# A change to a kernel

A Trainium2 kernel in raw Bass. Each change is traced through the code before it is run; then its result is given, and at the end why.

## The inputs

From the reference program:

~~~python
D_MODEL = 2048
BATCH = 1
SEQ = 512
DEPTH = 1
DEC_BATCH = 8
DEC_SEQ = 1
PAST_LEN = 4096
PAGE_SIZE = 128
D_MIX = D_MODEL
D_RET = D_MIX // 2
D_ATT = D_MIX - D_RET
HEAD_DIM = 128
N_RET_HEADS = D_RET // HEAD_DIM
N_ATT_HEADS = D_ATT // HEAD_DIM
N_KV_HEADS = 2
N_GROUP = N_ATT_HEADS // N_KV_HEADS
D_KV = N_KV_HEADS * HEAD_DIM
N_IDX_HEADS = 16
D_IDX = 128
TOPK_MAX = 256
RET_CHUNK = 128
Q_BLOCK = 128
ROPE_BASE = 10000.0
NORM_EPS = 1e-6
SPLITS = (D_RET, D_RET, D_RET, D_RET, D_ATT, D_KV, D_KV, D_ATT, N_IDX_HEADS * D_IDX, D_IDX, N_IDX_HEADS)
D_IN_PROJ = 4 * D_RET + 2 * D_ATT + 2 * D_KV + N_IDX_HEADS * D_IDX + D_IDX + N_IDX_HEADS
kernel_name = "hymba_retention_dsa_step"
_drawn_inputs = setup_inputs
def setup_inputs(seed: int = 0) -> dict:
    key = jax.random.key(seed)
    ks = jax.random.split(key, 12)
    n_pages = PAST_LEN // PAGE_SIZE
    n_used = DEC_BATCH * n_pages
    n_phys = n_used + (n_used + 3) // 4
    f32 = jnp.float32
    x_prompt = jax.random.normal(ks[0], (BATCH, SEQ, D_MODEL), f32)
    x_sample = jax.random.normal(ks[1], (DEC_BATCH, DEC_SEQ, D_MODEL), f32)
    cache_k = jax.random.normal(ks[2], (DEPTH, n_phys, PAGE_SIZE, N_KV_HEADS, HEAD_DIM), f32)
    cache_v = jax.random.normal(ks[3], (DEPTH, n_phys, PAGE_SIZE, N_KV_HEADS, HEAD_DIM), f32)
    cache_kidx = jax.random.normal(ks[4], (DEPTH, n_phys, PAGE_SIZE, D_IDX), f32)
    state_ret = jax.random.normal(ks[5], (DEPTH, DEC_BATCH, N_RET_HEADS, HEAD_DIM, HEAD_DIM), f32)
    page_table = jax.random.permutation(ks[6], n_phys)[:n_used].reshape(DEC_BATCH, n_pages).astype(jnp.int32)
    norm_g = 1.0 + 0.02 * jax.random.normal(ks[7], (DEPTH, D_MODEL), f32)
    w_in = jax.random.normal(ks[8], (DEPTH, D_MODEL, D_IN_PROJ), f32) * (D_MODEL ** -0.5)
    ret_norm_g = 1.0 + 0.02 * jax.random.normal(ks[9], (DEPTH, N_RET_HEADS, HEAD_DIM), f32)
    w_out = jax.random.normal(ks[10], (DEPTH, D_MIX, D_MODEL), f32) * (D_MIX ** -0.5)
    final_norm_g = 1.0 + 0.02 * jax.random.normal(ks[11], (D_MODEL,), f32)
    return {"x_prompt": x_prompt, "x_sample": x_sample, "cache_k": cache_k, "cache_v": cache_v,
            "cache_kidx": cache_kidx, "state_ret": state_ret, "page_table": page_table,
            "norm_g": norm_g, "w_in": w_in, "ret_norm_g": ret_norm_g, "w_out": w_out,
            "final_norm_g": final_norm_g}
def setup_inputs(seed=0):
    import zlib
    import numpy as np
    out = dict(_drawn_inputs(seed))
    spreads = {}
    factors = {}
    for name, (base, spread) in spreads.items():
        noise = np.random.default_rng([zlib.crc32(name.encode()), seed]).standard_normal(out[name].shape)
        drawn = base * np.exp(spread * noise) if base else spread * noise
        out[name] = __import__('jax').numpy.asarray(drawn.astype(out[name].dtype))
    for name, factor in factors.items():
        out[name] = (out[name] * factor).astype(out[name].dtype)
    return out
~~~

## The kernel

This version passes the check below. Parts that the changes do not touch are left out, as marked.

~~~python
import concourse.bass as bass
from concourse import mybir
from concourse.alu_op_type import AluOpType as ALU
from contextlib import ExitStack
F32 = mybir.dt.float32
F32R = mybir.dt.float32r
I32 = mybir.dt.int32
U32 = mybir.dt.uint32
ACT = mybir.ActivationFunctionType
AXX = mybir.AxisListType.X
P = 128
DM = 2048
T = 512
NS = 8
NT = T + NS
CUT = 2 * P
ARRIVAL = (0, 1, 4, 2, 3)
KT = DM // P
KC = KT // 2
# ... lines 20 to 22 left out
NIH = 16
# ... lines 24 to 28 left out
EPS = 1e-6
NEG = -1e30
TAKEN = -3e38
SCALE = P ** -0.5
NB_IN, NB = 35, 43
QT = T // P
SEG = {2: 0, 0: 384, 1: 512, 3: 768}
SEGW = 1280
LASTC = DM - 256
SEC = 4
# ... lines 39 to 42 left out
HP = 2
NKX = 9
NEWROW = float(1 << 22)
# ... lines 46 to 48 left out
def build(nc, x_prompt, x_sample, cache_k, cache_v, cache_kidx, state_ret, page_table, norm_g, w_in,
# ... lines 50 to 52 left out
    with ctx:
        def sb(name, shape, dt=F32):
            return ctx.enter_context(nc.sbuf_tensor(name, shape, dt))
        def sem(name):
            return ctx.enter_context(nc.semaphore(name))
        Hh = sb("Hh", [P, KT, NT], F32R)
        Hl = sb("Hl", [P, KT, NT], F32R)
        Wraw = sb("Wraw", [P, 2, KC, 256])
# ... lines 61 to 64 left out
        ident = sb("ident", [P, P])
# ... lines 66 to 73 left out
        pti = sb("pti", [NS * SEC, SPG], I32)
        ptf = sb("ptf", [NS * SEC, SPG + 1])
        posu = sb("posu", [P, 2 * NS], U32)
        rowf = sb("rowf", [P, 2 * NS])
        rowu = sb("rowu", [P, 2 * NS], U32)
        isnew = sb("isnew", [P, 2 * NS], I32)
# ... lines 80 to 85 stand in the diff
        ones = sb("ones", [1, P])
        base = nc.sbuf_base
        base = (base + 31) // 32 * 32
        room = nc.sbuf_usable_end - 32 - base
        at = {}
        def place(name, shape, dt, off):
# ... lines 92 to 102 left out
        xs0, o = place("xs0", [P, P], F32, o)
        gs0, o = place("gs0", [P, P], F32, o)
        same, o = place("same", [P, KT, NS], F32, o)
        same8, o = place("same8", [P, NS], F32, o)
# ... lines 107 to 123 left out
        wsT, o3 = place("wsT", [NS, 2, 4, 32], F32, o3)
# ... lines 125 to 162 left out
        OSn, o = place("OSn", [P, P], F32, o)
# ... lines 164 to 171 left out
        Y, o = place("Y", [P, QT, DM], F32, 0)
# ... lines 173 to 177 left out
        W0h = nc.alloc_sbuf_tensor_at("W0h", [P, KT, P + 2 * NIH], F32R, offset=mix_at)
        W0l = nc.alloc_sbuf_tensor_at("W0l", [P, KT, P], F32R, offset=mix_at + 4 * KT * 160)
        gb = nc.alloc_sbuf_tensor_at("gb", [P, DM], F32, offset=mix_at + 4 * KT * 288)
        grow = nc.alloc_sbuf_tensor_at("grow", [1, DM], F32, offset=mix_at + 4 * KT * 160)
        bank = [ctx.enter_context(nc.psum_tensor(f"bank{i}", [P, 512], F32)) for i in range(8)]
# ... lines 183 to 192 left out
        x_in = [sem(f"x_in{i}") for i in range(5)]
        gs_in = sem("sample_gains_in"); same_ready = sem("same_ready"); sum_mm = sem("sample_sum_mm"); nch = sem("norm_chain"); rstd = sem("rstd_ready"); gb_copied = sem("gain_rows_copied")
        x_sq = sem("x_sq"); st4_set = sem("st4_set"); g_tr = sem("g_tr"); g_row = sem("gain_row_in"); ones_set = sem("ones_set"); g_mm = sem("gain_rows_mm"); x_norm = sem("x_norm"); x_tr = sem("x_tr")
        h_hi = sem("h_hi"); h_lo = sem("h_lo")
        w_in_sem = [sem("w_landed0"), sem("w_landed1")]
        w_hi = sem("w_hi"); w_lo = sem("w_lo"); a_used = sem("chunk_a_used")
        acc_done = sem("acc_done"); acc_free = sem("acc_free")
# ... lines 200 to 204 left out
        pidx_ready = sem("pidx_ready"); kx_in = [sem(f"kx_in{i}") for i in range(NKX)]
        kx_tr = sem("kx_tr"); kt_ev = sem("kt_ev"); kq_mm = sem("kq_mm")
        sc_relu = sem("sc_relu"); sc_row = sem("sc_row"); sc_out = sem("sc_out"); bm_ready = sem("bm_ready")
        kv_tr = sem("kv_tr"); kv_ev = sem("kv_ev"); qb_ready = sem("qb_ready")
        al_mm = sem("al_mm"); al_bias = sem("al_bias"); al_max = sem("al_max"); al_exp = sem("al_exp")
        p_ready = sem("p_ready"); at_tr = sem("at_tr"); at_ev = sem("at_ev"); av_mm = sem("av_mm"); av_mix = sem("av_mix")
        rot_done = sem("rot_done")
        kn_tr = sem("kn_tr"); kn_ev = sem("kn_ev"); sT_mm = sem("sT_mm"); am_ready = sem("am_ready")
        vn_tr = sem("vn_tr"); vs_tr = sem("vs_tr"); vn_ev = sem("vn_ev"); vx_ready = sem("vx_ready"); u_mm = sem("u_mm"); s_ready = sem("s_ready")
        us_mm = sem("us_mm"); sn_ready = sem("sn_ready"); sp_in = sem("sp_in"); ro_mm = sem("ro_mm"); ro_stat = sem("ro_stat")
        ro_nrm = sem("ro_nrm"); os_ev = sem("os_ev"); rn_tr = sem("rn_tr"); rn_mix = sem("rn_mix"); ros_mm = sem("ros_mm")
        st_s_out = sem("st_s_out"); st_p_out = sem("st_p_out")
        gs_tr = sem("gs_tr"); gs_n = sem("gs_n")
        l1_done = sem("l1_done"); bn_done = sem("bn_done"); brow_ready = sem("brow_ready"); cand_in = sem("cand_in"); tab_out = sem("tab_out")
        s_pti = sem("s_pti"); sel_f = sem("sel_f"); sel_tr = sem("sel_tr"); posu_ready = sem("posu_ready")
        rowf_in = sem("rowf_in"); row_ready = sem("row_ready"); nkb_in = [sem("new_keys_in"), sem("new_values_in")]
        kg_in = sem("kg_in"); vg_in = sem("vg_in")
        kg_fix = sem("kg_fix"); vg_fix = sem("vg_fix"); sk_tr = sem("sk_tr"); sk_ev = sem("sk_ev"); sl_mm = sem("sl_mm")
# ... lines 223 to 229 stand in the diff
        wov = w_out[0].rearrange("(k p) c -> p k c", p=P)
        def pieces(n):
            if n == 0:
# ... lines 233 to 277 left out
        def _(sp):
            stores = [0]
            def store(dst, src, s=None):
                sp.dma_start(dst, src).then_inc(s or st_out, 16)
                if s is None:
                    stores[0] += 16
            def weights(n, a, step=None):
                v = step or Known(n)
                if n >= 1:
                    sp.wait_ge(w_lo, v(2, a - 1))
                src = wiv if n < NB_IN else wov
                k0 = ktile(n, a, 0)
                for dst, c, m in pieces(n):
                    columns = slice(c, c + m) if step is None else bass.ds(v(256, c - 256 * n), m)
                    sp.dma_start(Wraw[:, a, :, dst:dst + m], src[:, k0:k0 + KC, columns]).then_inc(w_in_sem[a], 16)
            def weight_loop(first, end):
                c = pieces(first)[0][1] - 256 * first
                with sp.Fori(first, end) as n:
                    step = Step(sp, n, (2, -1), (2, 0), (256, c))
                    weights(first, 0, step)
                    weights(first, 1, step)
            sp.dma_start(grow[:, :], norm_g).then_inc(g_row, 16)
            sp.dma_start(ident[:, :], c_ident).then_inc(s_ident, 16)
            sp.dma_start(gn[0:KT, :], norm_g[0].rearrange("(k p) -> k p", p=P)).then_inc(s_gin, 16)
# ... lines 302 to 307 stand in the diff
            sp.dma_start(rot[:, :, :], c_rot).then_inc(s_const, 16)
            sp.dma_start(ctri[:, :], c_bias).then_inc(s_const, 16)
            sp.dma_start(tri[:, :], c_tri).then_inc(s_const, 16)
            sp.dma_start(cols[:, :, :], c_cols).then_inc(s_const, 16)
            sp.dma_start(eye[:, :], c_eye).then_inc(s_const, 16)
            for s in range(SEC):
# ... lines 314 to 350 left out
            for h in range(NH):
# ... lines 352 to 363 left out
                if h == HP:
                    sp.wait_ge(row_ready, 1)
# ... lines 366 to 375 left out
            sp.wait_ge(gs_n, 2)
            sp.wait_ge(m_lo, KC)
            sp.wait_ge(m_lo2, KC)
            sp.dma_start(Y[:, :, :], x_prompt[0].rearrange("(t p) m -> p t m", p=P)).then_inc(y_res, 16)
# ... lines 380 to 391 stand in the diff
            sp.wait_ge(st_p_out, 16 * NH)
            sp.wait_ge(st_s_out, 16 * NH)
        @block.scalar
        def _(act):
            chain = [0]
            def link(ins):
                chain[0] += 1
                ins.then_inc(ach, 1)
                act.wait_ge(ach, chain[0])
            def hi(n, a, step=None):
                v = step or Known(n - 1)
                act.wait_ge(w_in_sem[a], v(16, landed(n) - 16 * (n - 1)))
                if n == 0:
                    nc.scalar.activation(W0h[:, KC * a:KC * a + KC, 0:P + NIH], Wraw[:, a, :, 0:P + NIH],
                                         ACT.Copy).then_inc(w_hi, 1)
                    return
                if n >= 2:
                    act.wait_ge(a_used, v(1, 0)) if a == 0 else act.wait_ge(acc_done, v(4, 4))
# ... lines 410 to 423 left out
            def evacuate(n, which=range(4)):
# ... lines 425 to 437 left out
                for place_ in which:
# ... lines 439 to 471 left out
                    else:
                        if place_ == 0 and n > NB_IN:
                            act.wait_ge(y_tr, 3 * (n - NB_IN))
                        ins = nc.scalar.activation(yT[:, t, s], src, ACT.Copy)
                    ins.then_inc(acc_free, 1)
            def squares(i, c):
                act.wait_ge(x_in[i], 16)
                if c:
                    act.wait_ge(x_sq, c)
                if i == QT:
                    nc.scalar.activation(junk[:, 0:P], xs0[:, :], ACT.Square, accum_out=xs2[:, 0:1]).then_inc(x_sq, 1)
                else:
                    nc.scalar.activation(junk[:, :], XT[:, i, :], ACT.Square,
                                         accum_out=st4[:, c:c + 1]).then_inc(x_sq, 1)
            def high(i):
                for g, v in enumerate(GROUPS[i]):
                    act.wait_ge(x_tr, v + 1)
# ... lines 489 to 502 stand in the diff
            squares(QT, 2)
            squares(2, 3)
            high(0)
            hi(0, 0)
            hi(0, 1)
            high(1)
# ... lines 509 to 519 left out
            nc.scalar.activation(kin[:, 0:QT, :].rearrange("p t d -> p (t d)"), bank[4][:, :], ACT.Copy).then_inc(ki_ev, 1)
# ... lines 521 to 523 left out
            nc.scalar.activation(wn[:, 1:QT, :], bank[6][:, NIH:NIH * QT].rearrange("p (t c) -> p t c", c=NIH),
                                 ACT.Copy, scale=NIH ** -0.5 * SCALE).then_inc(ki_ev, 1)
            act.wait_ge(ki_tr, 4)
            nc.scalar.activation(wn[0:NS, QT, :], bank[7][0:NS, 0:NIH], ACT.Copy,
                                 scale=NIH ** -0.5 * SCALE).then_inc(ki_ev, 1)
# ... lines 529 to 537 left out
            for t in range(1, QT):
                for h in range(NIH):
                    w = P * (t + 1)
                    act.wait_ge(si_mm, i + 1)
                    if i >= 2:
# ... lines 543 to 554 stand in the diff
                act.wait_ge(kx_tr, u + 1)
                if u >= 8:
                    act.wait_ge(kq_mm, (u - 8) // 4 + 1)
                nc.scalar.activation(kT[:, u % 8, :], bank[KB[u % 4]][:, :], ACT.Copy).then_inc(kt_ev, 1)
            def relu_group(G):
                act.wait_ge(kq_mm, G + 1)
                if G >= 2:
                    act.wait_ge(sc_row, G - 1)
                w = T if G < 16 else 2
                nc.scalar.activation((wiT, relu2)[G % 2][:, 0:w], bank[6 + G % 2][:, 0:w], ACT.Relu).then_inc(sc_relu, 1)
# ... lines 565 to 610 left out
            def attention(beta):
                h, what = (beta - 24) // 2, beta % 2
# ... lines 613 to 632 left out
            for h in range(NH):
# ... lines 634 to 653 left out
                nc.scalar.activation(kn[:, :, :].rearrange("p c d -> p (c d)"), bank[4][:, :], ACT.Copy,
                                     scale=cols[:, 1, h:h + 1]).then_inc(kn_ev, 1)
# ... lines 656 to 686 left out
            act.wait_ge(gs_n, 2)
            samples_high(0)
            def y_squares(k, which=range(5), step=None):
                v = step or Known(k + NB_IN + 1)
                c, k_ = bass.ds(v(256, -256 * (NB_IN + 1)), 256), v(1, -NB_IN - 1)
                for i in which:
                    r = rows(i)
                    act.wait_ge(y_add, v(3, i // 2 + 1 - 3 * (NB_IN + 1)))
                    nc.scalar.activation(mix[0:r, 4 + i, 0:256], Y[:, i, c] if i < QT else Ys[:, c], ACT.Square,
                                         accum_out=ysq[0:r, i, bass.ds(k_, 1)]).then_inc(y_sq, 1)
# ... lines 697 to 703 stand in the diff
            act.wait_ge(m_lo, KC)
            act.wait_ge(m_lo2, KC)
            with act.Fori(NB_IN + 1, NB - 1) as n:
                m = NB_IN + 1
                step = Step(act, n, (16, landed(m + 1) - 16 * m), (1, 0), (4, 1), (4, 2), (4, 3), (4, 4), (3, -3 * NB_IN),
# ... lines 709 to 721 left out
            nc.scalar.activation(Ys[:, LASTC // 2:LASTC], Ys[:, LASTC // 2:LASTC], ACT.Copy,
                                 scale=st4[0:NS, 44:45]).then_inc(fin_act, 1)
        @block.gpsimd
        def _(pool):
            def lo(n, a, step=None):
                v = step or Known(n)
                pool.wait_ge(w_hi, v(2, a + 1))
                nc.gpsimd.tensor_tensor(Wl[:, a, :, :], Wraw[:, a, :, :], Wh[:, a, :, :].bitcast(F32),
                                        ALU.subtract).then_inc(w_lo, 1)
# ... lines 731 to 736 left out
            def link(ins):
                chain[0] += 1
                ins.then_inc(nch, 1)
                pool.wait_ge(nch, chain[0])
            def norm_root(a, b):
                x, y, z = st4[:, a:b], xs2[:, 1:2], xs2[:, 2:3]
                g_ = nc.gpsimd
                link(g_.tensor_scalar(x, x, 1.0 / DM, EPS, ALU.mult, ALU.add))
                link(g_.tensor_scalar(y.bitcast(I32), x.bitcast(I32), -0.5, float(0x5f3759df), ALU.mult, ALU.add))
                for step in range(3):
                    link(g_.tensor_tensor(z, y, y, ALU.mult))
                    link(g_.tensor_tensor(z, z, x, ALU.mult))
                    link(g_.tensor_scalar(z, z, -0.5, 1.5, ALU.mult, ALU.add))
                    ins = g_.tensor_tensor(y if step < 2 else x, z, y, ALU.mult)
                    if step < 2:
                        link(ins)
# ... lines 753 to 760 stand in the diff
                k = slice(KC * a, KC * a + KC)
                nc.gpsimd.tensor_tensor(W0l[:, k, :], Wraw[:, a, :, 0:P], W0h[:, k, 0:P].bitcast(F32), ALU.subtract)
                nc.gpsimd.tensor_tensor(W0h[:, k, P + NIH:P + 2 * NIH], Wraw[:, a, :, P:P + NIH],
                                        W0h[:, k, P:P + NIH].bitcast(F32), ALU.subtract).then_inc(w_lo, 1)
# ... lines 765 to 785 left out
            def selected(buf, rows_of, j, landed_):
                for i in range(2):
                    for half in range(2):
# ... lines 789 to 796 stand in the diff
                pool.wait_ge(acc_free, 4 * (19 + 2 * h) + 2 * t + 2)
                nc.gpsimd.tensor_tensor(XS[:, t, :], XS[:, t, :], rot[:, 0, :], ALU.mult).then_inc(pch, 1)
                nc.gpsimd.tensor_tensor(XW[:, t, :], XW[:, t, :], rot[:, 1, :], ALU.mult).then_inc(pch, 1)
                pool.wait_ge(pch, 4 * h + 2 * t + 2)
                if h and t == 0:
                    pool.wait_ge(sT_mm, h)
                if h and t == 1:
                    pool.wait_ge(ro_mm, h)
                    pool.wait_ge(ros_mm, h)
                nc.gpsimd.tensor_tensor(kq[:, t, :], XS[:, t, 0:T], XW[:, t, 0:T], ALU.add).then_inc(rot_done, 1)
                if h == 0:
                    pool.wait_ge(pads_zero, 1)
                if t == 0:
                    nc.gpsimd.tensor_tensor(pads[:, 0, :].rearrange("p (g x) -> p g x", x=8)[:, 0:9:4, :],
                                            XS[:, 0, T:NT].unsqueeze(1).to_broadcast([P, 3, NS]),
                                            XW[:, 0, T:NT].unsqueeze(1).to_broadcast([P, 3, NS]), ALU.add).then_inc(kp_done, 1)
                else:
                    nc.gpsimd.tensor_tensor(QZ[:, :, 31:32], XS[:, 1, T:NT].unsqueeze(2), XW[:, 1, T:NT].unsqueeze(2),
                                            ALU.add).then_inc(qz_done, 1)
            for h in range(NH):
# ... lines 817 to 823 stand in the diff
                    new_keys(h - HP - 1)
# ... lines 825 to 841 stand in the diff
            def mix_low(half):
                for i in range(KC * half, KC * half + KC, 2):
                    k = ktile(NB_IN, half, i % KC)
                    pool.wait_ge(m_hi, i + 1)
                    nc.gpsimd.tensor_tensor(Hl[:, k, 0:T], mix[:, k, 0:T], Hh[:, k, 0:T].bitcast(F32),
# ... lines 847 to 851 left out
            def gain(v):
                c = bass.ds(v(256, -256 * 37), 256)
                pool.wait_ge(y_sq, v(5, 5 - 5 * 37))
                nc.gpsimd.tensor_tensor(Y[:, :, c], Y[:, :, c], gfb[:, c].unsqueeze(1).to_broadcast([P, QT, 256]),
                                        ALU.mult)
                nc.gpsimd.tensor_tensor(Ys[:, c], Ys[:, c], gfb[0:NS, c], ALU.mult).then_inc(y_gain, 1)
# ... lines 858 to 866 left out
        def _(dve):
            chain = [0]
            def link(ins):
                chain[0] += 1
                ins.then_inc(dch, 1)
                dve.wait_ge(dch, chain[0])
            v_ = nc.vector
            def rsqrt(x, done=None):
                r, w = x.shape
                y, z = rsq[0:r, 0, 0:w], rsq[0:r, 1, 0:w]
                link(v_.tensor_scalar(y.bitcast(I32), x.bitcast(I32), -0.5, float(0x5f3759df), ALU.mult, ALU.add))
                for step in range(3):
                    link(v_.tensor_tensor(z, y, y, ALU.mult))
                    link(v_.scalar_tensor_tensor(z, z, -0.5, x, ALU.mult, ALU.mult))
                    ins = v_.scalar_tensor_tensor(y if step < 2 else x, z, 1.5, y, ALU.add, ALU.mult)
                    if done and step == 2:
                        ins.then_inc(done, 1)
                    else:
                        link(ins)
            def scale(i, done):
                if done:
                    dve.wait_ge(rstd, done)
                if i == QT:
                    v_.scalar_tensor_tensor(xs0[:, :], xs0[:, :], st4[:, 2:3], gs0[:, :], ALU.mult, ALU.mult).then_inc(x_norm, 1)
                    return
                c = COLUMN[i]
                v_.scalar_tensor_tensor(XT[:, i, :], XT[:, i, :], st4[:, c:c + 1], gb[:, :],
                                        ALU.mult, ALU.mult).then_inc(x_norm, 1)
            def low(i):
                for g, v in enumerate(GROUPS[i]):
                    dve.wait_ge(h_hi, v + 1)
                    v_.tensor_tensor(h_tile(Hl, i, g), turned_tile(v), h_tile(Hh, i, g).bitcast(F32),
# ... lines 899 to 912 stand in the diff
            v_.tensor_scalar(st4[:, 1:2], st4[:, 1:2], 1.0 / DM, EPS, ALU.mult, ALU.add)
            dve.wait_ge(sum_mm, 1)
            link(v_.tensor_scalar(st4[:, 2:3], bank[3][:, 0:1], 1.0 / DM, EPS, ALU.mult, ALU.add))
            rsqrt(st4[:, 1:3])
            scale(1, 0)
            dve.wait_ge(gs_in, 16)
            scale(QT, 0)
# ... lines 920 to 929 stand in the diff
            dve.wait_ge(s_const, 80)
            dve.wait_ge(s_ptab, 16)
            dve.wait_ge(h_lo, 17)
            link(v_.tensor_tensor(ptm[:, :, :], ptb[:, :, :].rearrange("p b (s j) -> p (b s) j", s=SEC),
                                  cols[:, 7, :].unsqueeze(1).to_broadcast([P, NS * SEC, SPG]), ALU.mult))
            link(v_.tensor_reduce(pidf[:, :, :].rearrange("p b s -> p (b s)"), ptm[:, :, :], AXX, ALU.add))
            v_.tensor_scalar(pidx[:, :, :], pidf[:, :, :], float(RPP), cols[:, 5, 0:1], ALU.mult, ALU.add).then_inc(pidx_ready, 1)
# ... lines 937 to 939 left out
            dve.wait_ge(s_pti, 16 * SEC)
# ... lines 941 to 943 left out
            v_.tensor_copy(QS[:, :].rearrange("p (b x) -> p b x", x=32)[:, :, 0:NIH],
                           mix[:, :, T:NT].rearrange("p h b -> p b h")).then_inc(qs_ready, 1)
            dve.wait_ge(ki_ev, 4)
            v_.tensor_tensor(wsT[:, :, :, 0:NIH], wn[0:NS, QT, :].unsqueeze(1).unsqueeze(1).to_broadcast([NS, 2, 4, NIH]),
                             eye[0:NS, :].rearrange("b (g j) -> b g j", g=2).unsqueeze(3).to_broadcast([NS, 2, 4, NIH]),
                             ALU.mult).then_inc(ws_ready, 1)
            i = 0
            for t in range(1, QT):
                w = P * (t + 1)
# ... lines 953 to 959 stand in the diff
                    else:
                        v_.tensor_scalar(r, relu, wn[:, t, h:h + 1], None, ALU.mult).then_inc(si_acc, 1)
                    i += 1
            dve.wait_ge(si_acc, i)
# ... lines 964 to 988 left out
            def candidate_rows(k):
                bits = bterm[:, :].bitcast(U32)
                if k == 0:
                    link(v_.tensor_scalar(bits, besti[:, :], 7, None, ALU.logical_shift_right))
                elif k == 1:
                    link(v_.tensor_copy(bpage[:, :], bits))
                elif k == 2:
                    link(v_.tensor_scalar(bits, besti[:, :], P - 1, None, ALU.bitwise_and))
                elif k == 3:
                    link(v_.tensor_copy(brow[:, :], bits))
                elif k % 2 == 0:
                    j = (k - 4) // 2
                    link(v_.tensor_scalar(bterm[:, :], bpage[:, :], float(j), ptf[:, j:j + 1], ALU.is_equal, ALU.mult))
                elif k < ROWS - 1:
                    link(v_.tensor_tensor(brow[:, :], brow[:, :], bterm[:, :], ALU.add))
                else:
                    v_.tensor_tensor(brow[:, :], brow[:, :], bterm[:, :], ALU.add).then_inc(brow_ready, 1)
# ... lines 1006 to 1131 left out
            for h in range(NH):
# ... lines 1133 to 1166 left out
                v_.tensor_tensor(vx[:, :, :], vst[:, :].bitcast(F32).unsqueeze(1).to_broadcast([G3, NS, P]),
                                 eye[:, :].unsqueeze(2).to_broadcast([G3, NS, P]), ALU.mult).then_inc(vx_ready, 1)
                dve.wait_ge(sT_mm, h + 1)
                v_.scalar_tensor_tensor(am[:, :, :], bank[6][:, :].rearrange("p (c i) -> p c i", c=4), cols[:, 0, h:h + 1],
                                        tri[:, :].unsqueeze(1).to_broadcast([P, 4, P]), ALU.mult, ALU.mult).then_inc(am_ready, 1)
# ... lines 1172 to 1175 left out
                for c in range(1, 4):
                    dve.wait_ge(s_ready, 4 * h + c)
                    v_.scalar_tensor_tensor(stt[:, c, :], stt[:, c - 1, :], cols[:, 4, h:h + 1],
                                            bank[4][:, P * c:P * c + P], ALU.mult, ALU.add).then_inc(s_ready, 1)
                dve.wait_ge(sp_in, 16 * (h + 1))
                for j in range(2):
                    dve.wait_ge(us_mm, 2 * h + j + 1)
                    r = sp_[:, 4 * j:4 * j + 4, :].rearrange("p b e -> p (b e)")
# ... lines 1184 to 1193 stand in the diff
                    new_token(0, h - HP)
            samples_low(KC, 1)
            stats(NH - 1)
# ... lines 1197 to 1204 left out
            v_.tensor_scalar(OSn[:, :], OSn[:, :], mv[:, 0, 0:1], st4[:, 28:29],
                             ALU.subtract, ALU.mult).then_inc(gs_n, 1)
            gated(NH - 1)
            mix_low(1, range(3, 4))
            dve.wait_ge(gs_tr, 1)
# ... lines 1210 to 1212 left out
            v_.tensor_tensor(mix[:, 0:NH, T:NT], OSn[:, 0:64].rearrange("p (h b) -> p h b", h=NH),
                             mix[:, 0:NH, T:NT], ALU.mult).then_inc(gs_n, 1)
            samples_low(0, 2)
            dve.wait_ge(y_res, 48)
            def y_block(v, which=range(3)):
                c = bass.ds(v(256, 0), 256)
                for j in which:
                    dve.wait_ge(y_tr, v(3, j + 1))
                    if j < 2:
                        r = Y[:, 2 * j:2 * j + 2, c]
                        ins = v_.tensor_tensor(r, r, bank[4 + j][:, :].rearrange("p (t m) -> p t m", t=2), ALU.add)
                    else:
                        ins = v_.tensor_tensor(Ys[:, c], Ys[:, c], bank[6][0:NS, 0:256], ALU.add)
# ... lines 1226 to 1241 stand in the diff
            dve.wait_ge(y_rs, 1)
# ... lines 1243 to 1256 stand in the diff
        def _(pe):
            mm = nc.tensor.matmul
            def part(n, a, i, step=None):
# ... lines 1260 to 1265 left out
                for k in range(KC):
                    kk = ktile(n, a, k)
                    if n == NB_IN and i == 0:
                        pe.wait_ge(m_lo2 if k % 2 else m_lo, (KC * a + k) // 2 + 1)
                    if n == NB_IN and half == 1 and k == 0:
                        pe.wait_ge(ms_lo, a + 1)
                    wh, wl = Wh[:, a, k, tile_cols(t)], Wl[:, a, k, tile_cols(t)]
# ... lines 1273 to 1278 left out
            def chunk(n, a, between={}, step=None):
                pe.wait_ge(w_lo, (step or Known(n))(2, a + 1))
                for place_, i in enumerate((0, 2) if indexing(n) else banks(n)):
                    if place_ in between:
                        between[place_]()
                    last = part(n, a, i, step)
                if a == 0:
                    last.then_inc(a_used, 1)
            def turn(out, in_, k=P):
                return nc.tensor.transpose(out, in_, ident[0:k, 0:k])
# ... lines 1289 to 1296 left out
            def turn_tokens(i, done):
# ... lines 1298 to 1302 left out
                for g, v in enumerate(GROUPS[i]):
                    if v >= 9:
                        pe.wait_ge(h_lo, 9 if v == 12 else v - 7 if v < 12 else v - 3)
# ... lines 1306 to 1310 left out
            turn(bank[7][:, 0:KT + NH], gn[:, :], KT + NH).then_inc(g_tr, 1)
            keep_busy(16, 6)
            pe.wait_ge(same_ready, 1)
            pe.wait_ge(x_sq, 3)
            pe.wait_ge(gb_copied, 4)
            mm(bank[3][:, 0:1], same[:, :, :].rearrange("p k b -> p (k b)"), xs2[:, 0:1], start=True, stop=True).then_inc(sum_mm, 1)
            keep_busy(8, 6)
            turn_tokens(0, 1)
# ... lines 1319 to 1352 stand in the diff
                last = turn(bank[4][:, P * t:P * t + P], kiT[:, tok(t)])
            last.then_inc(ki_tr, 1)
            turn(bank[5][0:NS, 0:P], kiT[:, T:NT]).then_inc(ki_tr, 1)
# ... lines 1356 to 1368 left out
            for t in range(1, QT):
                for h in range(NIH):
# ... lines 1371 to 1373 left out
                    if i >= 4:
                        pe.wait_ge(si_relu, i - 3)
                    mm(bank[4 + i % 4][:, 0:w], mix[:, h, tok(t)], kiT[:, 0:w], start=True, stop=True).then_inc(si_mm, 1)
# ... lines 1377 to 1383 stand in the diff
                G, j = u // 4, u % 4
                v, half = 4 * (G // 2) + j, G % 2
                pe.wait_ge(kx_in[v % NKX], 16 * (v // NKX + 1))
# ... lines 1387 to 1393 stand in the diff
                    c = P * (KPR // 2 * half + q)
                    last = turn(bank[KB[u % 4]][:, P * q:P * q + P], kx[v % NKX][:, c:c + P])
                last.then_inc(kx_tr, 1)
            def products(G):
                pe.wait_ge(kt_ev, 4 * G + 4)
                if G >= 2:
                    pe.wait_ge(sc_relu, G - 1)
                for j in range(4):
                    last = mm(bank[6 + G % 2][32 * j:32 * j + 32, :], qs[:, 4 * (G // 2 % 2) + j, :], kT[:, (4 * G + j) % 8, :],
                              start=True, stop=True, tile_position=(0, 32 * j))
                last.then_inc(kq_mm, 1)
# ... lines 1405 to 1411 stand in the diff
                turn_keys(u)
            pe.wait_ge(qs_ready, 1)
            pe.wait_ge(si_relu, i)
            for G in range(16):
                for u in range(4 * G + 4, 4 * G + 7):
# ... lines 1417 to 1624 left out
            def turn_y(k, which=range(3), step=None):
                v = step or Known(k + NB_IN + 1)
                pe.wait_ge(acc_free, v(4, -2 if which == (0,) else 0))
                if k:
                    pe.wait_ge(y_add, v(3, -3 * (NB_IN + 1)))
                for j in which:
                    if j < 2:
                        for t in range(2):
                            for m in range(2):
                                last = turn(bank[4 + j][:, 256 * t + P * m:256 * t + P * m + P], yT[:, m, tok(2 * j + t)])
                    else:
                        for m in range(2):
# ... lines 1637 to 1645 stand in the diff
            with pe.Fori(NB_IN + 2, NB - 1) as n:
                m = NB_IN + 2
                step = Step(pe, n, (2, 1), (2, 2), (4, -3), (4, -2), (4, -1), (4, 0), (3, -3 * (NB_IN + 1)))
                chunk(m, 0, step=step)
# ... lines 1650 to 1652 left out
            pe.wait_ge(w_lo, 2 * n + 1)
# ... lines 1654 to 1657 left out
            pe.wait_ge(w_lo, 2 * n + 2)
# ... lines 1659 to 1667 left out
    half = 64
# ... lines 1669 to 1712 left out
    for i, shape in enumerate(_OUTS):
# ... lines 1714 to 1717 left out
~~~

## The check

Each version is built for the chip and then run in the instruction-level simulator with its race detector on. The run must end, and the outputs must be finite and agree with the reference within bounds. A version can fail by a data race, a semaphore race, a deadlock, NaN or inf, wrong values, a read of memory that it has not written, or a refusal by the build. The simulator fills memory that was never written with NaN and refuses most reads of bytes that still belong to an earlier tile.

## Change 1, to the kernel above

~~~diff
--- before.py
+++ after.py
@@ -80,6 +80,7 @@
         st4 = sb("st4", [P, 64])
         rsq = sb("rsq", [P, 2, 8])
         ysq = sb("ysq", [P, 5, 8])
+        ysum = sb("ysum", [P, 5])
         bnst = sb("bnst", [P, 4, 6])
         mv = sb("mv", [P, 4, 2])
         top8 = sb("top8", [P, 8])
@@ -223,7 +224,7 @@
         sl_max = sem("sl_max"); sl_exp = sem("sl_exp"); sp_ready = sem("sp_ready"); spt_tr = sem("spt_tr"); spt_ev = sem("spt_ev")
         so_mm = sem("so_mm"); so_acc = sem("so_acc"); so_tr = sem("so_tr"); so_mix = sem("so_mix")
         pads_zero = sem("pads_zero"); kp_done = sem("k_pad_done"); vp_done = sem("v_pad_done"); qz_done = sem("q_windows_done"); vs_ev = sem("vs_ev"); m_hi = sem("m_hi"); ms_hi = sem("m_samples_hi"); ms_lo = sem("m_samples_lo"); m_lo = sem("m_lo_even"); m_lo2 = sem("m_lo_odd")
-        y_res = sem("y_res"); y_tr = sem("y_tr"); y_add = sem("y_add"); y_sq = sem("y_sq"); y_gain = sem("y_gain"); y_rs = sem("y_rs")
+        y_res = sem("y_res"); y_tr = sem("y_tr"); y_add = sem("y_add"); y_sq = sem("y_sq"); y_gain = sem("y_gain"); y_rs = sem("y_rs"); y_mean = sem("y_mean")
         fin_act = sem("fin_act"); fin_dve = sem("fin_dve")
         KB = (3, 4, 5, 2)
         wiv = w_in[0].rearrange("(k p) c -> p k c", p=P)
@@ -302,6 +303,10 @@
             sp.dma_start(gn[KT:KT + NH, :], ret_norm_g[0]).then_inc(s_gin, 16)
             sp.dma_start(gs0[:, :], norm_g[0].rearrange("(k c) -> k c", k=KT).unsqueeze(1).to_broadcast([KT, NS, P])
                          ).then_inc(gs_in, 16)
+            sp.dma_start(xs0[:, :], x_sample[:, 0, :].rearrange("b (k c) -> k b c", k=KT)).then_inc(x_in[QT], 16)
+            sp.wait_ge(x_in[1], 16)
+            weights(0, 0)
+            weights(0, 1)
             sp.wait_ge(x_in[3], 16)
             sp.dma_start(ptb[:, :, :].rearrange("p b j -> p (b j)"),
                          page_table.rearrange("b j -> (b j)").partition_broadcast(P)).then_inc(s_ptab, 16)
@@ -380,12 +385,14 @@
             sp.dma_start(Ys[:, :], x_sample.rearrange("b o m -> (b o) m")).then_inc(y_res, 16)
             sp.dma_start(gfb[:, :], final_norm_g.partition_broadcast(P)).then_inc(y_res, 16)
             weight_loop(NB_IN + 2, NB)
-            for i, by_act, by_dve in ((0, 1, 1), (1, 1, 3), (2, 2, 4), (3, 2, 6)):
+            left, right, whole = slice(0, DM // 2), slice(DM // 2, DM), slice(0, DM)
+            for i, c, by_act, by_dve in ((0, whole, 2, 1), (1, whole, 2, 3), (3, left, 2, 4), (2, left, 3, 4), (2, right, 4, 5),
+                                         (3, right, 4, 7)):
                 sp.wait_ge(fin_act, by_act)
                 sp.wait_ge(fin_dve, by_dve)
-                store(y_prompt[0, P * i:P * i + P, :], Y[:, i, :])
-            sp.wait_ge(fin_dve, 7)
-            sp.wait_ge(fin_act, 3)
+                store(y_prompt[0, P * i:P * i + P, c], Y[:, i, c])
+            sp.wait_ge(fin_dve, 8)
+            sp.wait_ge(fin_act, 5)
             store(y_sample.rearrange("b o m -> (b o) m"), Ys[:, :])
             sp.wait_ge(st_out, stores[0])
             sp.wait_ge(kin_out, 32)
@@ -489,14 +496,9 @@
                     nc.scalar.activation(h_tile(Hh, i, g), turned_tile(v), ACT.Copy).then_inc(h_hi, 1)
             def rows_in(i):
                 act.dma_start(XT[:, i, :], x_prompt[0, P * i:P * i + P, :]).then_inc(x_in[i], 16)
-            def first_weights(a):
-                act.dma_start(Wraw[:, a, :, 0:144], wiv[:, KC * a:KC * a + KC, 8704:8848]).then_inc(w_in_sem[a], 16)
             rows_in(0)
             rows_in(1)
-            act.dma_start(xs0[:, :], x_sample[:, 0, :].rearrange("b (k c) -> k b c", k=KT)).then_inc(x_in[QT], 16)
             rows_in(2)
-            first_weights(0)
-            first_weights(1)
             rows_in(3)
             squares(0, 0)
             squares(1, 1)
@@ -543,12 +545,12 @@
                         act.wait_ge(si_acc, i - 1)
                     else:
                         act.wait_ge(acc_free, 36)
-                    nc.scalar.activation(bank[1 + i % 2][:, 0:w], bank[4 + i % 4][:, 0:w], ACT.Relu).then_inc(si_relu, 1)
+                    nc.scalar.activation(bank[i % 2][:, 0:w], bank[4 + i % 4][:, 0:w], ACT.Relu).then_inc(si_relu, 1)
                     i += 1
             act.wait_ge(ws_tr, 1)
             act.wait_ge(ws_zero, 1)
             nc.scalar.activation(wsel[:, :, :].rearrange("p g (s x) -> p g s x", s=SEC)[:, :, :, 0:NS],
-                                 bank[0][:, 0:2 * NS].rearrange("p (g b) -> p g b", g=2).unsqueeze(2).to_broadcast([P, 2, SEC, NS]),
+                                 bank[2][:, 0:2 * NS].rearrange("p (g b) -> p g b", g=2).unsqueeze(2).to_broadcast([P, 2, SEC, NS]),
                                  ACT.Copy).then_inc(wsel_ready, 1)
             act.wait_ge(qs_ready, 1)
             def keys_out(u):
@@ -697,7 +699,8 @@
             def y_scale(i):
                 act.wait_ge(y_rs, i // 2 + 1)
                 act.wait_ge(y_gain, 7)
-                nc.scalar.activation(Y[:, i, 0:LASTC], Y[:, i, 0:LASTC], ACT.Copy, scale=st4[:, 40 + i:41 + i]).then_inc(fin_act, 1)
+                for c in (slice(0, DM // 2), slice(DM // 2, LASTC)):
+                    nc.scalar.activation(Y[:, i, c], Y[:, i, c], ACT.Copy, scale=st4[:, 40 + i:41 + i]).then_inc(fin_act, 1)
             hi(NB_IN + 1, 0)
             evacuate(NB_IN)
             hi(NB_IN + 1, 1)
@@ -753,8 +756,6 @@
                 ins.then_inc(rstd, 1)
             pool.wait_ge(x_sq, 1)
             norm_root(0, 1)
-            pool.wait_ge(x_sq, 4)
-            norm_root(3, 4)
             pool.wait_ge(g_mm, 4)
             for a in range(2):
                 pool.wait_ge(w_hi, a + 1)
@@ -789,8 +790,8 @@
                         m = half * NS + 2 * j + i
                         nc.gpsimd.indirect_dma_start(buf[:, 2 * i + half, :], None, rows_of, bass.IndirectOffsetOnAxis(
                             ap=rowu[:, m:m + 1], axis=0)).then_inc(landed_, 16)
-            def candidate_rows(which):
-                for m in which:
+            def candidate_rows(j):
+                for m in (2 * j, 2 * j + 1, NS + 2 * j, NS + 2 * j + 1):
                     nc.gpsimd.indirect_dma_start(rowf[:, m:m + 1], None, row_table, bass.IndirectOffsetOnAxis(
                         ap=posu[:, m:m + 1], axis=0)).then_inc(rowf_in, 16)
             def rotary(h, t):
@@ -817,7 +818,7 @@
                 n = 19 + 2 * h
                 lo(n, 0)
                 if 0 < h - HP <= 4:
-                    pool.wait_ge(row_ready, 1)
+                    pool.wait_ge(row_ready, h - HP)
                     pool.wait_ge(sk_tr, 2 * (h - HP - 1))
                     if h - HP > 1:
                         pool.wait_ge(kg_fix, h - HP - 1)
@@ -825,17 +826,14 @@
                     selected(kg, kr, h - HP - 1, kg_in)
                 lo(n, 1)
                 lo(n + 1, 0)
+                rotary(h, 0)
+                lo(n + 1, 1)
+                rotary(h, 1)
                 if h == HP:
                     pool.wait_ge(tab_out, 16 * SEC)
                     pool.wait_ge(posu_ready, 1)
-                    candidate_rows(range(NS))
-                rotary(h, 0)
-                if h == HP:
-                    candidate_rows(range(NS, NS + 2))
-                lo(n + 1, 1)
-                rotary(h, 1)
-                if h == HP:
-                    candidate_rows(range(NS + 2, 2 * NS))
+                if 0 <= h - HP < 4:
+                    candidate_rows(h - HP)
                 if 0 < h - HP <= 4:
                     pool.wait_ge(so_mm, h - HP - 1)
                     selected(vg, vr, h - HP - 1, vg_in)
@@ -899,14 +897,14 @@
                                      ALU.subtract).then_inc(h_lo, 1)
             v_.memset(ysq[:, :, :], 0.0)
             v_.memset(ones[:, :], 1.0).then_inc(ones_set, 1)
-            dve.wait_ge(s_ident, 16)
-            link(v_.tensor_reduce(same8[:, :], ident[:, :].rearrange("p (k b) -> p b k", k=KT), AXX, ALU.add))
-            v_.tensor_copy(same[:, :, :], same8[:, :].unsqueeze(1).to_broadcast([P, KT, NS])).then_inc(same_ready, 1)
             for i in range(4):
                 dve.wait_ge(g_mm, i + 1)
                 v_.tensor_copy(gb[:, 512 * i:512 * i + 512], bank[i][:, :]).then_inc(gb_copied, 1)
             dve.wait_ge(g_tr, 1)
             link(v_.tensor_copy(gains_T[:, :], bank[7][:, 0:KT + NH]))
+            dve.wait_ge(s_ident, 16)
+            link(v_.tensor_reduce(same8[:, :], ident[:, :].rearrange("p (k b) -> p b k", k=KT), AXX, ALU.add))
+            v_.tensor_copy(same[:, :, :], same8[:, :].unsqueeze(1).to_broadcast([P, KT, NS])).then_inc(same_ready, 1)
             dve.wait_ge(gb_copied, 4)
             scale(0, 1)
             dve.wait_ge(x_sq, 2)
@@ -920,10 +918,10 @@
             low(0)
             low(1)
             low(QT)
-            scale(2, 2)
             dve.wait_ge(x_sq, 5)
-            link(v_.tensor_scalar(st4[:, 4:5], st4[:, 4:5], 1.0 / DM, EPS, ALU.mult, ALU.add))
-            rsqrt(st4[:, 4:5])
+            link(v_.tensor_scalar(st4[:, 3:5], st4[:, 3:5], 1.0 / DM, EPS, ALU.mult, ALU.add))
+            rsqrt(st4[:, 3:5])
+            scale(2, 0)
             scale(3, 0)
             low(2)
             low(3)
@@ -953,7 +951,7 @@
                 r = bm[:, SEG[t]:SEG[t] + w]
                 for h in range(NIH):
                     dve.wait_ge(si_relu, i + 1)
-                    relu = bank[1 + i % 2][:, 0:w]
+                    relu = bank[i % 2][:, 0:w]
                     if h:
                         dve.wait_ge(si_acc, i)
                         v_.scalar_tensor_tensor(r, relu, wn[:, t, h:h + 1], r, ALU.mult, ALU.add).then_inc(si_acc, 1)
@@ -1184,10 +1182,12 @@
                     v_.scalar_tensor_tensor(r, r, float(1.0 - 2.0 ** (-5 - h)), bank[(5, 7)[j]][:, :],
                                             ALU.mult, ALU.add).then_inc(sn_ready, 1)
                 topk(8 if h != HP - 1 else 6 * SELS)
-                if h == HP:
-                    dve.wait_ge(rowf_in, 16 * 2 * NS)
-                    v_.tensor_scalar(isnew[:, :], rowf[:, :], NEWROW / 2, None, ALU.is_gt)
-                    v_.tensor_scalar(rowu[:, :], rowf[:, :], float(cache_k.shape[1] * P - 1), None, ALU.min).then_inc(row_ready, 1)
+                if 0 <= h - HP < 4:
+                    dve.wait_ge(rowf_in, 64 * (h - HP + 1))
+                    pair = [x[:, :].rearrange("p (f b) -> p f b", f=2)[:, :, 2 * (h - HP):2 * (h - HP) + 2]
+                            for x in (rowf, isnew, rowu)]
+                    v_.tensor_scalar(pair[1], pair[0], NEWROW / 2, None, ALU.is_gt)
+                    v_.tensor_scalar(pair[2], pair[0], float(cache_k.shape[1] * P - 1), None, ALU.min).then_inc(row_ready, 1)
                 if 0 < h - HP <= 4:
                     new_token(1, h - HP - 1)
                 if 0 <= h - HP < 4:
@@ -1226,16 +1226,20 @@
                     ins.then_inc(y_add, 1)
             def y_rsqrt(a, b):
                 s = st4[:, 40 + a:40 + b]
-                link(v_.tensor_reduce(s, ysq[:, a:b, :], AXX, ALU.add))
-                link(v_.tensor_scalar(s, s, 1.0 / DM, EPS, ALU.mult, ALU.add))
+                v_.scalar_tensor_tensor(s, ysq[:, a:b, 7], 1.0 / DM, ysum[:, a:b], ALU.mult, ALU.add).then_inc(y_mean, 1)
+                dve.wait_ge(y_mean, 2 if a else 1)
                 rsqrt(s, y_rs)
             def last_block(i):
                 r = Y[:, i, LASTC:DM]
                 v_.scalar_tensor_tensor(r, r, st4[:, 40 + i:41 + i], gfb[:, LASTC:DM], ALU.mult, ALU.mult).then_inc(fin_dve, 1)
-            def other_blocks(i):
-                v_.tensor_scalar(Y[:, i, 0:LASTC], Y[:, i, 0:LASTC], st4[:, 40 + i:41 + i], None, ALU.mult).then_inc(fin_dve, 1)
+            def other_blocks(i, c):
+                v_.tensor_scalar(Y[:, i, c], Y[:, i, c], st4[:, 40 + i:41 + i], None, ALU.mult).then_inc(fin_dve, 1)
+            left, right = slice(0, DM // 2), slice(DM // 2, LASTC)
             with dve.Fori(0, 7) as k:
                 y_block(Step(dve, k, (256, 0), (3, 1), (3, 2), (3, 3)))
+            dve.wait_ge(y_sq, 35)
+            link(v_.tensor_reduce(ysum[:, :], ysq[:, :, 0:7], AXX, ALU.add))
+            link(v_.tensor_scalar(ysum[:, :], ysum[:, :], 1.0 / DM, EPS, ALU.mult, ALU.add))
             y_block(Known(7), (0,))
             dve.wait_ge(y_sq, 37)
             y_rsqrt(0, 2)
@@ -1243,14 +1247,15 @@
             last_block(0)
             last_block(1)
             dve.wait_ge(y_gain, 7)
-            other_blocks(1)
+            other_blocks(1, slice(0, LASTC))
             y_block(Known(7), (1, 2))
             dve.wait_ge(y_sq, 40)
             y_rsqrt(2, 5)
             dve.wait_ge(y_rs, 2)
+            other_blocks(3, left)
             last_block(2)
             last_block(3)
-            other_blocks(3)
+            other_blocks(3, right)
             v_.scalar_tensor_tensor(Ys[:, LASTC:DM], Ys[:, LASTC:DM], st4[0:NS, 44:45], gfb[0:NS, LASTC:DM], ALU.mult, ALU.mult)
             v_.tensor_scalar(Ys[:, 0:LASTC // 2], Ys[:, 0:LASTC // 2], st4[0:NS, 44:45], None, ALU.mult).then_inc(fin_dve, 1)
         @block.tensor
@@ -1319,34 +1324,42 @@
             keep_busy(8, 2)
             turn_tokens(1, 2)
             turn_tokens(QT, 3)
-            def index_keys(a, s):
+            def key_bank(s):
                 half = s.start >= CUT
-                out = bank[half][:, s.start - CUT * half:s.stop - CUT * half]
+                return bank[half][:, s.start - CUT * half:s.stop - CUT * half]
+            def keys_high(a, s, first=None):
                 for k in range(KC * a, KC * a + KC):
-                    wh = W0h[:, k, 0:P]
-                    mm(out, wh, Hh[:, k, s], start=(k == 0), stop=False)
-                    mm(out, wh, Hl[:, k, s], start=False, stop=False)
-                    last = mm(out, W0l[:, k, :], Hh[:, k, s], start=False, stop=(k == KT - 1))
+                    if first and k % 4 == 0:
+                        pe.wait_ge(h_hi, first + k // 4)
+                    mm(key_bank(s), W0h[:, k, 0:P], Hh[:, k, s], start=(k == 0), stop=False)
+                    mm(key_bank(s), W0l[:, k, :], Hh[:, k, s], start=False, stop=False)
+            def keys_low(s):
+                for k in range(KT):
+                    last = mm(key_bank(s), W0h[:, k, 0:P], Hl[:, k, s], start=False, stop=(k == KT - 1))
                 return last
-            def index_weights(s):
+            def index_weights(s, what):
                 out = bank[2][0:2 * NIH, s.start - P:s.stop - P]
+                H = Hh if what == "high" else Hl
                 for k in range(KT):
                     wi = W0h[:, k, P:P + 2 * NIH]
-                    mm(out, wi, Hh[:, k, s], start=(k == 0), stop=False)
-                    last = mm(out, wi, Hl[:, k, s], start=False, stop=(k == KT - 1))
+                    last = mm(out, wi, H[:, k, s], start=(what == "high" and k == 0), stop=(what == "low" and k == KT - 1))
                 return last
+            pe.wait_ge(h_hi, 8)
+            for a in range(2):
+                pe.wait_ge(w_lo, a + 1)
+                keys_high(a, slice(0, CUT))
             pe.wait_ge(h_lo, 8)
-            pe.wait_ge(w_lo, 1)
-            index_keys(0, slice(0, CUT))
+            keys_low(slice(0, CUT)).then_inc(acc_done, 1)
+            index_weights(slice(P, CUT), "high")
             turn_tokens(2, 4)
-            pe.wait_ge(w_lo, 2)
-            index_keys(1, slice(0, CUT)).then_inc(acc_done, 1)
-            index_weights(slice(P, CUT))
+            index_weights(slice(P, CUT), "low")
             turn_tokens(3, 5)
+            for a in range(2):
+                keys_high(a, slice(CUT, NT), 14)
+            index_weights(slice(CUT, NT), "high")
             pe.wait_ge(h_lo, 17)
-            index_keys(0, slice(CUT, NT))
-            index_keys(1, slice(CUT, NT)).then_inc(acc_done, 1)
-            index_weights(slice(CUT, NT)).then_inc(acc_done, 2)
+            keys_low(slice(CUT, NT)).then_inc(acc_done, 1)
+            index_weights(slice(CUT, NT), "low").then_inc(acc_done, 2)
             chunk(1, 0)
             chunk(1, 1)
             for t in range(QT):
@@ -1377,7 +1390,7 @@
                     i += 1
             pe.wait_ge(ws_ready, 1)
             for g in range(2):
-                last = turn(bank[0][:, NS * g:NS * g + NS], wsT[:, g, :, :].rearrange("a b h -> a (b h)"), NS)
+                last = turn(bank[2][:, NS * g:NS * g + NS], wsT[:, g, :, :].rearrange("a b h -> a (b h)"), NS)
             last.then_inc(ws_tr, 1)
             qs = QS[:, :].rearrange("p (b m) -> p b m", b=NS)
             def turn_keys(u):
@@ -1387,7 +1400,7 @@
                 if u >= 4:
                     pe.wait_ge(kt_ev, u - 3)
                 elif u == 3:
-                    pe.wait_ge(si_acc, i)
+                    pe.wait_ge(wsel_ready, 1)
                 elif u:
                     pe.wait_ge(si_relu, i - 4 + u)
                 for q in range(KPR // 2):
@@ -1405,7 +1418,8 @@
             def row_product(G):
                 s, g, half = G // 4, G // 2 % 2, G % 2
                 pe.wait_ge(sc_relu, G + 1)
-                pe.wait_ge(wsel_ready, 1)
+                if G < 2:
+                    pe.wait_ge(si_acc, i)
                 mm(bank[half][32 * half:32 * half + NS * SEC, :], wsel[:, g, NS * SEC * s:NS * SEC * s + NS * SEC],
                    (wiT, relu2)[half][:, 0:T], start=(G < 2), stop=(G >= 14), tile_position=(0, 32 * half)).then_inc(sc_row, 1)
             for u in range(4):
@@ -1637,9 +1651,10 @@
                             last = turn(bank[6][0:NS, P * m:P * m + P], yT[:, m, T:NT])
                     last.then_inc(y_tr, 1)
             chunk(NB_IN, 0, {1: lambda: outputs(NH - 1), 3: lambda: turn_outputs(NH - 1)})
-            pe.wait_ge(gs_n, 1)
-            turn(bank[7][:, 0:P], OSn[:, :]).then_inc(gs_tr, 1)
-            chunk(NB_IN, 1)
+            def turn_samples():
+                pe.wait_ge(gs_n, 1)
+                turn(bank[7][:, 0:P], OSn[:, :]).then_inc(gs_tr, 1)
+            chunk(NB_IN, 1, {1: turn_samples})
             chunk(NB_IN + 1, 0)
             turn_y(0)
             chunk(NB_IN + 1, 1)
~~~

### Trace

1. Hunks in order.
- New SBUF tensor `ysum` [P,5]; new semaphore `y_mean`.
- SP takes over the `xs0` load and block-0 weights (`weights(0,0/1)` after `x_in[1]`); ACT loses them.
- SP output stores split into halves with new `fin_act`/`fin_dve` counts.
- ACT index relu writes `bank[i % 2]`; `wsel` reads `bank[2]`.
- `y_scale` becomes two instructions.
- Pool drops `norm_root(3, 4)` and `wait_ge(x_sq, 4)`.
- Pool `candidate_rows(j)`: four gathers per head; `row_ready` wait becomes `h - HP`.
- DVE `same8`/`same` moved after the `gb` copies; `st4[:, 3:5]` normed on DVE; relu read from `bank[i % 2]`.
- DVE `isnew`/`rowu` written per column pair, `rowf_in` waited at `64 * (h - HP + 1)`.
- DVE `ysum`, new `y_rsqrt`, split `other_blocks`.
- PE: `keys_high`/`keys_low`, split `index_weights`, `wsT` turned into `bank[2]`, `wsel_ready`/`si_acc` waits moved, `turn_samples` placed inside `chunk(NB_IN, 1)`.

2. Block-0 weights. `weights(0, a)` skips the `w_lo` wait and adds 16 per piece to `w_in_sem[a]`. `hi` waits for `landed(n)`. The bodies of `pieces(0)` and `landed` are left out. The printed `if n == 0:` branch shows that `pieces` covers block 0. `xs0` keeps its semaphore `x_in[QT]`.

3. Moved `same`: can it deadlock? DVE now waits `g_mm` 1..4 and `g_tr` before `same_ready`. PE increments `g_tr` before `pe.wait_ge(same_ready, 1)`, and it already waited `gb_copied` 4 at the same place, so the `g_mm` matmuls come earlier. No cycle forms.

4. `st4[:, 3:5]`. The removed Pool block took `wait_ge(x_sq, 4)` and the second `rstd` increment with it. The printed wait for `rstd` 2, `scale(2, 2)`, becomes `scale(2, 0)`. `dve.wait_ge(x_sq, 5)` covers columns 3 and 4, because `squares` chains on `x_sq`. `rsqrt` without `done` links its last step before `scale(2, 0)` reads the scalar. Width 2 fits `rsq`.

5. PE accumulation flags. Bank 0: `start` only at k=0 of `keys_high(0, ...)`, `stop` at the end of `keys_low`. Bank 1 takes columns 0..264 in one group. Bank 2: the first group, columns 0..128, finishes "high" then "low" before the second group's `start` (columns 128..392). The Trainium skill, "PSUM — Partial Sum Buffer", states that `first_mm` clears bits and leaves data, so the finished group keeps its values. `turn_tokens(2, 4)` now runs inside the open bank-2 group; its target banks are left out. The preceding `keep_busy(8, 2)` is issued before the group opens.

6. PE waits on `Hh`. Groups: tiles 0 and 1 give `h_hi` 1..8, the samples 9, tile 2 gives 10..13, tile 3 gives 14..17. `wait_ge(h_hi, 8)` covers `slice(0, CUT)`. In the second slice, k=0,4,8,12 wait 14,15,16,17, matching four k-tiles per group. `Hl` reads follow `h_lo` 8 and 17. `w_lo` 1 and 2 precede the `W0l` and `wi` reads. Is there a cycle? `scale(2, 0)` now needs `x_sq` 5; `squares(3, 4)` on ACT is left out, after `high(1)`, which needs only turns that PE issues before these matmuls.

7. Bank swap. Relu i writes `bank[i % 2]` after `si_acc >= i - 1`, or `acc_free` 36 for i < 2. `wsT` goes into `bank[2]` after `ws_ready` and after the `si_mm` matmuls with their `si_relu` waits. `turn_keys(3)` writes `KB[3] = 2` after `wsel_ready`, which the `wsel` read of bank 2 increments. `row_product` G=0,1 write banks 0 and 1 after `si_acc >= i` (48), the last DVE read. These close.

8. Tail counts. ACT: `y_scale` of tile 0 gives `fin_act` 1,2; tile 2 gives 3 (left), 4; `Ys` gives 5. The calls are left out, but the old table (1, 2, 3) fixes the tiles. DVE: `last_block(0)`=1, `last_block(1)`=2, `other_blocks(1)`=3, tile 3 left=4, `last_block(2)`=5, `last_block(3)`=6, tile 3 right=7, `Ys`=8. The stores (0,2,1), (1,2,3), (3 left,4), (2 left, act 3), (2 right, act 4, dve 5), (3 right, 7) and the final 8 and 5 all agree.

9. `ysum`. `y_sq` 35 is seven blocks of five squares, so columns 0..7 exclusive are written; all 128 rows were zeroed by the memset. Both writes are linked. Is `y_sq` 35 reachable? It needs `y_add` 21, which the loop has produced. Column 7 is read after `y_sq` 37 and 40. `y_mean` reaches 1 for a=0, then 2 for a=2. The value is `col7/DM + (sum/DM + EPS)`, the same mean.

10. Columns. `candidate_rows(j)` fills 2j, 2j+1, 8+2j, 9+2j; `pair` with f=2, b=8 covers the same columns; `selected` reads `half * NS + 2 * j + i`. j=0: 0,1,8,9. j=3: 6,7,14,15. `row_ready` reaches j+1 after DVE head HP+j, and Pool waits `h - HP` before `selected(kg, ..., h - HP - 1)`. The `vg` gather of group j follows that same wait.

11. `rowf_in` is now shared by four batches with waits at 64, 128, 192, 256. Before, one wait at 256 counted all sixteen gathers. Can a later batch help meet an earlier wait? h=2: Pool issues batch 0; DVE waits 64, then increments `row_ready` to 1. h=3: Pool waits `row_ready >= 1` at the top of the trip, before `candidate_rows(1)` at its end. h=4 waits 2 before batch 2; h=5 waits 3 before batch 3. Each `row_ready` increment follows the DVE wait for the previous batch, so when DVE waits for 64(j+1) only batches 0..j have been issued, and the count is the full total. The Trainium skill, "DMA: Bandwidth & Descriptors", warns of shared counts filled by later DMAs; `pool.wait_ge(row_ready, h - HP)` removes that case.

12. Deadlock in that chain? DVE head h waits for a batch issued after Pool's `rotary(h, 1)`; rotary needs `sT_mm`, `ro_mm`, `ros_mm` at h, from the previous head. `new_token(0, h - HP)` follows the `pair` write. Pool at h=3 waiting for `row_ready` 1 existed before; DVE's increment needs only head h-1 work, whose `lo` calls Pool has issued. SP waits `row_ready` 1 at `h == HP`; what follows is left out.

13. `isnew` has no increment of its own; the next DVE instruction carries `row_ready`. Its reader `new_token` is left out: `new_token(1, h - HP - 1)` uses an earlier group, and `new_token(0, h - HP)` concerns the new token of the current group. Whether it reads `isnew` unlinked cannot be seen. Its adjacency at h=HP is as before; for h=3..5 `new_token(1, ...)` stands between.

14. `turn_samples` writes `bank[7]` after the first part of `chunk(NB_IN, 1)`, still behind `gs_n` 1. `gs_n` 1 needs `samples_low(KC, 1)` and `stats`, which come earlier on DVE; part 0 of half 1 waits `m_lo`/`m_lo2` up to 8. DVE's `mix_low(1, range(3, 4))` precedes `wait_ge(gs_tr, 1)`, so that dependency resolves. The sample-half part waits `ms_lo` 2, from `samples_low(0, 2)` after `gs_tr`; the turn must precede it. `banks(n)` is left out; place 1 is early.

15. No printed line leads to a fault. The riskiest new access is the per-batch read of `rowf` on a shared semaphore, closed by `pool.wait_ge(row_ready, h - HP)`. Remaining exposure lies in left-out code: bank 2 during `turn_tokens(2, 4)`, and `banks(n)`. The forecast is a pass.

Verdict before the run: it passes the check (chance of passing: 66 in 100).

### Result

The version failed with a data race.

~~~text
PsumBankConflict: PSUM bank conflict (core 0): PE WRITE(bank0) and the earlier DVE READ(bank0) both use PSUM bank 0, partitions 0-31, and nothing orders them: the earlier instruction is DVE instruction #29 and engine PE is only synchronized with DVE instructions through #25.
Prior Instruction I-2596 : DVE TensorTensor wait:S[h_hi]>=5 out=[dt.float32r@Hl_set+128:[[8320, 128], [520, 4], [1, 128]]] in=[dt.float32@bank0_set:[[512, 128], [1, 512]], dt.float32@Hh_set+128:[[8320, 128], [520, 4], [1, 128]]] op=AluOpType.subtract  update:S[h_lo]++1
Current Instruction I-4725 :  PE Matmult wait:S[w_lo]>=1 out=[dt.float32@bank0_set:[[512, 128], [1, 256]]] in=[dt.float32r@Hh_set:[[8320, 128], [1, 256]], dt.float32r@W0h_121_set:[[2560, 128], [1, 128]]] start_tensor_calc=True stop_tensor_calc=False tile_size=(128, 128) tile_position=(0, 0) 
~~~

## Trying a fix

The current instruction is the first matmul of `keys_high(0, slice(0, CUT))`: PE writes bank 0 behind `w_lo` 1. The prior one is DVE's `low(1)` for group v = 4: it waits `h_hi` 5, reads all 512 columns of bank 0 and raises `h_lo` to 5. The old order waited `h_lo` 8 before any matmul of the keys; the change moved it behind `keys_high` and put `h_hi` 8 there, which orders only ACT's reads. If DVE #29 is v = 4, #25 is v = 0, likely the last read PE has waited for. Bank 0 needs `h_lo` 5 before the first matmul, while `Hl` may keep its wait of 8. Bank 1's `keys_high` follows v = 16's wait for `h_lo` 13, and bank 2 follows `h_lo` 8, so neither repeats the slip.

~~~diff
--- before.py
+++ after.py
@@ -1346,4 +1346,5 @@
                 return last
             pe.wait_ge(h_hi, 8)
+            pe.wait_ge(h_lo, 5)
             for a in range(2):
                 pe.wait_ge(w_lo, a + 1)
~~~

`h_lo` 5 comes after DVE's read of group 4, so the matmul into bank 0 is ordered behind it. DVE reaches that count from `h_hi` and turns already issued, so no cycle forms and no count changes. The risk is a second fault hidden behind the first: `isnew` and `rowu` written per pair, the place of `turn_samples`, or the relu banks. Their printed waits close, but left-out readers keep the chance moderate. Chance of passing: 70 in 100.

The patched version passed the check.

The run confirms that DVE's unread group in bank 0 was the whole failure under this check (not run on a chip). The patch cures it: `pe.wait_ge(h_lo, 5)` orders the matmul behind that read, while `h_lo` 8 still guards `Hl` and stands before the first matmul into bank 2. That banks 1 and 2 are free rests on the left-out bank map, which the try did not say; the pass agrees with it.

## Why change 1 failed

The Trainium skill, "PSUM — Partial Sum Buffer", states the rule: two engines on one bank and quadrant need an ordering semaphore. A collision raises a hardware error, and colliding reads mostly return wrong data. Before the change, one `pe.wait_ge(h_lo, 8)` did two jobs: it made `Hl` ready and freed the bank. A chip would be harmed whenever the matmul writes before that read has finished (not run).

The trace in hindsight. Step 6 went wrong by omission. Its statements "`wait_ge(h_hi, 8)` covers `slice(0, CUT)`" and "`Hl` reads follow `h_lo` 8 and 17" hold for the matmul inputs only. It treated `h_lo` as readiness of an input and never asked what else the moved wait had ordered. Step 5 checked bank 0 for accumulation flags, not for earlier readers.

The bank map of `turned_tile` is left out, but the printed code pointed at it. `low` reads `turned_tile(v)` after `h_hi`, so DVE's read comes after ACT's copy. The printed lines of `turn_tokens` wait for `h_lo` `if v >= 9`, before later turns, which points to `h_lo` as the signal that frees a bank. Two tiles of 2048 columns fill eight banks of 512, so bank 0 likely held a group that DVE had yet to read.

Step 15, "No printed line leads to a fault", is false, and so is its forecast of a pass. The exposures it listed stand unchanged in the patched version, which passed.

To carry over. When matmuls are moved above a semaphore wait because they do not need the data it signals, check whether that wait also ordered another engine's earlier read or write of the PSUM bank and quadrants they write. If it did, keep a wait that still orders that access.
